# Reordering of the conv tiles within the SSM block schedule, and a fused Newton step in the layer norm

A Trainium2 kernel in raw Bass, reviewed for correctness before it was run.

## The reference

~~~python
import math
import jax, jax.numpy as jnp
from jax import lax
import numpy as np
D_MODEL = 1024
BATCH = 1
SEQ = 512
DEPTH = 1
MEM_LEN = 256
N_BRANCH = 3
CONV_WIDTH = D_MODEL // 2
CONV_TAPS = 3
SSM_WIDTH = D_MODEL // 2
SSM_GROUP = 16
SSM_GROUPS = SSM_WIDTH // SSM_GROUP
SSM_STATE = 64
XATTN_HEADS = 4
XATTN_HEAD_DIM = 128
XATTN_WIDTH = XATTN_HEADS * XATTN_HEAD_DIM
D_FF = 4 * D_MODEL
GATE_COLS = N_BRANCH * D_MODEL
IN_COLS = GATE_COLS + 3 * CONV_WIDTH + SSM_WIDTH + XATTN_WIDTH
ALPHA = (2.0 * DEPTH) ** 0.25
BETA = (8.0 * DEPTH) ** -0.25
LN_EPS = 1e-5
DT_MIN = 1e-3
DT_MAX = 1e-1
kernel_name = "hybrid_gated_conv_s5_xattn_deepnorm"
def layer_norm(x, g, b):
    xf = x.astype(jnp.float32)
    mu = jnp.mean(xf, axis=-1, keepdims=True)
    var = jnp.mean(jnp.square(xf - mu), axis=-1, keepdims=True)
    y = (xf - mu) * lax.rsqrt(var + LN_EPS) * g.astype(jnp.float32) + b.astype(jnp.float32)
    return y.astype(x.dtype)
def causal_dwconv(z, w):
    s = z.shape[1]
    zp = jnp.pad(z, ((0, 0), (CONV_TAPS - 1, 0), (0, 0)))
    y = w[0] * zp[:, 0:s]
    for k in range(1, CONV_TAPS):
        y = y + w[k] * zp[:, k:k + s]
    return y
def _complex_affine_combine(e1, e2):
    a1r, a1i, b1r, b1i = e1
    a2r, a2i, b2r, b2i = e2
    ar = a1r * a2r - a1i * a2i
    ai = a1r * a2i + a1i * a2r
    br = a2r * b1r - a2i * b1i + b2r
    bi = a2r * b1i + a2i * b1r + b2i
    return (ar, ai, br, bi)
def s5_mixer(u, lam_re, lam_im, log_dt, b_re, b_im, c_re, c_im, d_skip):
    bsz, s, _ = u.shape
    f32 = jnp.float32
    uf = u.astype(f32).reshape(bsz, s, SSM_GROUPS, SSM_GROUP)
    lr = lam_re.astype(f32)
    li = lam_im.astype(f32)
    dt = jnp.exp(log_dt.astype(f32))[:, None]
    mag = jnp.exp(lr * dt)
    abar_r = mag * jnp.cos(li * dt)
    abar_i = mag * jnp.sin(li * dt)
    den = lr * lr + li * li
    nr = abar_r - 1.0
    ni = abar_i
    kr = (nr * lr + ni * li) / den
    ki = (ni * lr - nr * li) / den
    br_ = b_re.astype(f32)
    bi_ = b_im.astype(f32)
    bbar_r = kr[..., None] * br_ - ki[..., None] * bi_
    bbar_i = kr[..., None] * bi_ + ki[..., None] * br_
    bu_r = jnp.einsum("bsgh,gph->bsgp", uf, bbar_r)
    bu_i = jnp.einsum("bsgh,gph->bsgp", uf, bbar_i)
    a_r = jnp.broadcast_to(abar_r, bu_r.shape)
    a_i = jnp.broadcast_to(abar_i, bu_r.shape)
    _, _, st_r, st_i = lax.associative_scan(_complex_affine_combine, (a_r, a_i, bu_r, bu_i), axis=1)
    y = (jnp.einsum("bsgp,ghp->bsgh", st_r, c_re.astype(f32))
         - jnp.einsum("bsgp,ghp->bsgh", st_i, c_im.astype(f32)))
    y = y.reshape(bsz, s, SSM_WIDTH) + d_skip.astype(f32) * uf.reshape(bsz, s, SSM_WIDTH)
    return y.astype(u.dtype)
def memory_cross_attention(q, mem, w_kv, w_xo):
    bsz, s, _ = q.shape
    kv = jnp.einsum("bmd,dn->bmn", mem, w_kv)
    k, v = jnp.split(kv, 2, axis=-1)
    qh = q.reshape(bsz, s, XATTN_HEADS, XATTN_HEAD_DIM)
    kh = k.reshape(bsz, -1, XATTN_HEADS, XATTN_HEAD_DIM)
    vh = v.reshape(bsz, -1, XATTN_HEADS, XATTN_HEAD_DIM)
    scores = jnp.einsum("bshd,bmhd->bhsm", qh, kh).astype(jnp.float32) * (XATTN_HEAD_DIM ** -0.5)
    probs = jax.nn.softmax(scores, axis=-1).astype(vh.dtype)
    o = jnp.einsum("bhsm,bmhd->bshd", probs, vh).reshape(bsz, s, XATTN_WIDTH)
    return jnp.einsum("bsc,cd->bsd", o, w_xo)
def setup_inputs(seed: int = 0) -> dict:
    key = jax.random.key(seed)
    ks = jax.random.split(key, 32)
    f32 = jnp.float32
    L, D = DEPTH, D_MODEL
    def nrm(k, shape, std):
        return jax.random.normal(k, shape, f32) * std
    x = jax.random.normal(ks[0], (BATCH, SEQ, D), f32)
    mem = jax.random.normal(ks[1], (BATCH, MEM_LEN, D), f32)
    w_in = nrm(ks[2], (L, D, IN_COLS), D ** -0.5)
    b_gate = nrm(ks[3], (L, GATE_COLS), 0.02)
    conv_w = nrm(ks[4], (L, CONV_TAPS, CONV_WIDTH), CONV_TAPS ** -0.5)
    w_conv_out = nrm(ks[5], (L, CONV_WIDTH, D), CONV_WIDTH ** -0.5)
    n_idx = jnp.arange(SSM_STATE, dtype=f32)
    ssm_lam_re = -0.5 + nrm(ks[6], (L, SSM_GROUPS, SSM_STATE), 0.01)
    ssm_lam_im = math.pi * n_idx + nrm(ks[7], (L, SSM_GROUPS, SSM_STATE), 0.01)
    ssm_log_dt = jax.random.uniform(ks[8], (L, SSM_GROUPS), f32, math.log(DT_MIN), math.log(DT_MAX))
    bstd = (2.0 * SSM_GROUP) ** -0.5
    ssm_b_re = nrm(ks[9], (L, SSM_GROUPS, SSM_STATE, SSM_GROUP), bstd)
    ssm_b_im = nrm(ks[10], (L, SSM_GROUPS, SSM_STATE, SSM_GROUP), bstd)
    cstd = (2.0 * SSM_STATE) ** -0.5
    ssm_c_re = nrm(ks[11], (L, SSM_GROUPS, SSM_GROUP, SSM_STATE), cstd)
    ssm_c_im = nrm(ks[12], (L, SSM_GROUPS, SSM_GROUP, SSM_STATE), cstd)
    ssm_d = nrm(ks[13], (L, SSM_WIDTH), 1.0)
    w_glu = nrm(ks[14], (L, SSM_WIDTH, 2 * D), SSM_WIDTH ** -0.5)
    w_k = nrm(ks[15], (L, D, XATTN_WIDTH), D ** -0.5)
    w_v = nrm(ks[16], (L, D, XATTN_WIDTH), BETA * D ** -0.5)
    w_kv = jnp.concatenate([w_k, w_v], axis=-1)
    w_xattn_out = nrm(ks[17], (L, XATTN_WIDTH, D), XATTN_WIDTH ** -0.5)
    w_out = nrm(ks[18], (L, D, D), BETA * D ** -0.5)
    ln1_g = 1.0 + nrm(ks[19], (L, D), 0.02)
    ln1_b = nrm(ks[20], (L, D), 0.02)
    w_up = nrm(ks[21], (L, D, D_FF), BETA * D ** -0.5)
    b_up = nrm(ks[22], (L, D_FF), 0.02)
    w_down = nrm(ks[23], (L, D_FF, D), BETA * D_FF ** -0.5)
    b_down = nrm(ks[24], (L, D), 0.02)
    ln2_g = 1.0 + nrm(ks[25], (L, D), 0.02)
    ln2_b = nrm(ks[26], (L, D), 0.02)
    return {"x": x, "mem": mem, "w_in": w_in, "b_gate": b_gate, "conv_w": conv_w,
            "w_conv_out": w_conv_out, "ssm_lam_re": ssm_lam_re, "ssm_lam_im": ssm_lam_im,
            "ssm_log_dt": ssm_log_dt, "ssm_b_re": ssm_b_re, "ssm_b_im": ssm_b_im,
            "ssm_c_re": ssm_c_re, "ssm_c_im": ssm_c_im, "ssm_d": ssm_d, "w_glu": w_glu,
            "w_kv": w_kv, "w_xattn_out": w_xattn_out, "w_out": w_out, "ln1_g": ln1_g,
            "ln1_b": ln1_b, "w_up": w_up, "b_up": b_up, "w_down": w_down, "b_down": b_down,
            "ln2_g": ln2_g, "ln2_b": ln2_b}
def reference(x, mem, w_in, b_gate, conv_w, w_conv_out, ssm_lam_re, ssm_lam_im, ssm_log_dt,
              ssm_b_re, ssm_b_im, ssm_c_re, ssm_c_im, ssm_d, w_glu, w_kv, w_xattn_out, w_out,
              ln1_g, ln1_b, w_up, b_up, w_down, b_down, ln2_g, ln2_b):
    bsz, s, d = x.shape
    splits = [GATE_COLS, GATE_COLS + 3 * CONV_WIDTH, GATE_COLS + 3 * CONV_WIDTH + SSM_WIDTH]
    for l in range(DEPTH):
        proj = jnp.einsum("bsd,dn->bsn", x, w_in[l])
        gate_pre, conv_in, u, q = jnp.split(proj, splits, axis=-1)
        gates = jax.nn.sigmoid(gate_pre + b_gate[l]).reshape(bsz, s, N_BRANCH, d)
        cb, cc, ch = jnp.split(conv_in, 3, axis=-1)
        y_a = jnp.einsum("bsc,cd->bsd", cb * causal_dwconv(cc * ch, conv_w[l]), w_conv_out[l])
        y_s = jax.nn.gelu(s5_mixer(u, ssm_lam_re[l], ssm_lam_im[l], ssm_log_dt[l], ssm_b_re[l],
                                   ssm_b_im[l], ssm_c_re[l], ssm_c_im[l], ssm_d[l]))
        glu_a, glu_b = jnp.split(jnp.einsum("bsc,cn->bsn", y_s, w_glu[l]), 2, axis=-1)
        y_b = glu_a * jax.nn.sigmoid(glu_b)
        y_c = memory_cross_attention(q, mem, w_kv[l], w_xattn_out[l])
        merged = gates[:, :, 0] * y_a + gates[:, :, 1] * y_b + gates[:, :, 2] * y_c
        x = layer_norm(ALPHA * x + jnp.einsum("bsd,de->bse", merged, w_out[l]), ln1_g[l], ln1_b[l])
        hdn = jnp.square(jax.nn.relu(jnp.einsum("bsd,df->bsf", x, w_up[l]) + b_up[l]))
        x = layer_norm(ALPHA * x + jnp.einsum("bsf,fd->bsd", hdn, w_down[l]) + b_down[l],
                       ln2_g[l], ln2_b[l])
    return x
_drawn_inputs = setup_inputs
def setup_inputs(seed=0):
    import zlib
    import numpy as np
    out = dict(_drawn_inputs(seed))
    spreads = {}
    factors = {'mem': 3.587,
     'b_gate': 8.0,
     'ssm_lam_re': 64.0,
     'ssm_lam_im': 64.0,
     'ssm_log_dt': 64.0,
     'ssm_b_re': 64.0,
     'ssm_b_im': 64.0,
     'ssm_c_re': 64.0,
     'ssm_c_im': 64.0,
     'w_kv': 3.24,
     'w_xattn_out': 3.472,
     'ln1_g': 7.688,
     'ln1_b': 7.938,
     'b_up': 6.91,
     'b_down': 50.357,
     'ln2_g': 22.319,
     'ln2_b': 22.109,
     'ssm_d': 3.602,
     'w_glu': 3.12}
    for name, (base, spread) in spreads.items():
        noise = np.random.default_rng([zlib.crc32(name.encode()), seed]).standard_normal(out[name].shape)
        drawn = base * np.exp(spread * noise) if base else spread * noise
        out[name] = __import__('jax').numpy.asarray(drawn.astype(out[name].dtype))
    for name, factor in factors.items():
        out[name] = (out[name] * factor).astype(out[name].dtype)
    return out
~~~

## The kernel before

This version passed the check below.

Parts that the change does not touch are left out, as marked.

~~~python
import math
from collections import namedtuple
from contextlib import ExitStack
import numpy as np
import concourse.bass as bass
from concourse import mybir
F32 = mybir.dt.float32
F32R = mybir.dt.float32r
I32 = mybir.dt.int32
ALU = mybir.AluOpType
ACT = mybir.ActivationFunctionType
AX = mybir.AxisListType
P = 128
S = 512
D = 1024
M = 256
KD = D // P
ST = S // P
MT = M // P
CW = D // 2
CT = CW // P
HEADS = CT
GROUPS, GCH, NST = 32, 16, 64
PAIRS = GROUPS // 2
L = 8
NCH = S // L
BLK = CT
BP = PAIRS // BLK
BG = 2 * BP
UNIT = 1024
RING, RING2, RAW2 = 5, 8, 4
ALPHA = 2.0 ** 0.25
EPS = 1e-5
SCALE = float(P) ** -0.5
GATE_COLS = 3 * D
CONV_COL, U_COL, Q_COL = GATE_COLS, GATE_COLS + 3 * CW, GATE_COLS + 4 * CW
LR, LI, LDT, BGATE, BUP, CONVW = 0, 16, 32, 48, 72, 104
N_VEC = CONVW + 3 * CT
STEPS = [("X", 0), ("X", 1), ("k", 0), ("k", 1), ("X", 2), ("dt", 0), ("k", 2), ("X", 3), ("prm", 0), ("k", 3), ("X", 4),
         ("split", 0), ("X", 5), ("C", 0), ("ssm", 0), ("v", 0), ("ssm", 1), ("v", 1), ("q", 0), ("ssm", 2), ("ssm", 3),
         ("q", 1), ("S", 0), ("q", 2), ("T", 0), ("S", 1), ("q", 3), ("O", 0), ("T", 1), ("S", 2), ("u", 0), ("O", 1), ("ssm", 4),
         ("T", 2), ("S", 3), ("u", 1), ("O", 2), ("ssm", 5), ("T", 3), ("u", 2), ("ssm", 6), ("O", 3), ("u", 3), ("c", 0),
         ("UT", 0), ("UT", 1), ("UT", 2), ("UT", 3), ("QT", 0), ("KM", 0), ("V", 0), ("c", 1), ("c", 2),
         ("Y", 0), ("QT", 1), ("KM", 1), ("V", 1), ("c", 3), ("YT", 0), ("c", 4), ("c", 5),
         ("Y", 1), ("QT", 2), ("KM", 2), ("V", 2), ("c", 6), ("YT", 1), ("c", 7), ("c", 8),
         ("Y", 2), ("QT", 3), ("KM", 3), ("V", 3), ("c", 9), ("YT", 2), ("c", 10), ("Y", 3), ("c", 11), ("YT", 3)]
TILES = [s for s in STEPS if s[0] in ("k", "v", "q", "u", "c")]
SPLIT_TILES = [s for s in TILES if s[0] in ("k", "v", "q")]
PRO_UNITS = []
for _s in TILES:
    if _s in (("v", 0), ("u", 0)):
        PRO_UNITS += [(_s[0], i) for i in range(4)]
    elif _s[0] not in "vu":
        PRO_UNITS.append(_s)
UNIT_OF = {s: n for n, s in enumerate(PRO_UNITS)}
N_PRO = len(PRO_UNITS)
N_TILES = {"k": CT, "v": MT, "q": HEADS, "u": 4, "c": 3 * CT}
MIX_UNITS = 5
OUT0 = N_PRO + MIX_UNITS * KD
FF0 = OUT0 + 8
QUARTERS, FQ_TILES, FQ_UNITS = 4, 8, 16
LEAD = 4
def row_of(step):
    return 4 * (step % 2) + 3 - step // 2
def units_after(step):
    kind, i = step
    if kind in "vu":
        return UNIT_OF[kind, 0] + (4 if i == N_TILES[kind] - 1 else 0)
    return UNIT_OF[step] + 1
def split_for(step):
    kind, i = step
    if kind in "vu" and i < N_TILES[kind] - 1:
        return UNIT_OF[kind, 0] + RING
    limit = N_PRO if STEPS.index(step) < STEPS.index(("KM", BLK - 1)) else N_PRO + RING
    return min(units_after(step) + (1 if kind == "k" else LEAD), limit)
def parts_before(step):
    return len([x for x in TILES[:TILES.index(step) + 1] if x[0] in "vu" and x[1] < N_TILES[x[0]] - 1])
def conv_part(n):
    ct, part = divmod(n, 3)
    return ct, part, CONV_COL + (CW, 2 * CW, 0)[part] + ct * P
MAGIC = 1.5 * 2.0 ** 23
LOG2E = 1.0 / math.log(2.0)
LN2_HI, LN2_LO = 0.693359375, math.log(2.0) - 0.693359375
TWO_PI_1 = 6.28125
TWO_PI_2 = round((2 * math.pi - TWO_PI_1) * 2 ** 19) / 2.0 ** 19
TWO_PI_3 = 2 * math.pi - TWO_PI_1 - TWO_PI_2
ANGLE_MAX = 1.0e5
N_TURNS = 7
DT, MAG, ANG, CANG, SIN, COS, T1, T2, T3, T4, KR, KI, RDEN, MAG8, PH = range(15)
PI_BELOW = 3.1415925
def place(nc, stack, plan, found):
    room = 0
    for item in plan:
        if isinstance(item, list):
            sizes = []
            for turn in item:
                with ExitStack() as inner:
                    sizes.append(place(nc, inner, turn, found))
            stack.enter_context(nc.sbuf_tensor(f"room{len(found)}", [P, max(sizes)], F32))
            room += max(sizes)
        else:
            name, dims, dt = item
            found[name] = stack.enter_context(nc.sbuf_tensor(name, [P, *dims], dt))
            room += int(np.prod(dims))
    return room
def f32(name, *dims):
    return name, dims, F32
def hi_lo(name, *dims):
    return [(name + "_hi", dims, F32R), (name + "_lo", dims, F32R)]
def buffers(nc, stack):
    attention = hi_lo("q", 2, S) + [f32("probs", ST, M)] + hi_lo("pT", MT, S)
    block_tables = [f32("Qr", BP, L, GCH), f32("Qi", BP, L, GCH), f32("W1r", BP, P), f32("W1i", BP, P),
                    f32("W3", BG, P), f32("SBr", BP, 2, NCH), f32("SBi", BP, 2, NCH), f32("vr", BP, NCH),
                    f32("vi", BP, NCH), f32("ta", BP, NCH), f32("tb", BP, NCH), f32("cc", S), f32("cy", S)]
    ssm = [f32("Br", PAIRS, GCH), f32("Bi", PAIRS, GCH),
           f32("CT", 2, PAIRS, GCH), f32("BDr", BP, 2, GCH), f32("BDi", BP, 2, GCH),
           f32("pwr", L + 1, PAIRS), f32("pwi", L + 1, PAIRS), f32("rvr", L, PAIRS), f32("rvi", L, PAIRS), f32("sm", 18, PAIRS), ("smi", (PAIRS,), I32),
           f32("Din", PAIRS), f32("patt", GCH), f32("DD", BP, GCH), f32("Pr", PAIRS, NCH),
           f32("Pi", PAIRS, NCH), f32("M8", BP, NCH), f32("CAr", 2, BP, L + 1, GCH),
           f32("CAi", 2, BP, L + 1, GCH), f32("Km", BP, P), f32("U8", GROUPS, NCH),
           f32("Yn", L, BP, GCH), f32("cz", S + 2 * NCH), f32("pool_tmp", 2, L + 1, GCH)]
    plan = [
        f32("ident", P), f32("prmT", N_VEC), f32("small", 64),
        *hi_lo("xT", KD, S),
        f32("raw", RING, UNIT), *hi_lo("w", RING, UNIT),
        [[*hi_lo("o", CT, S), [[*hi_lo("kT", HEADS, M), *hi_lo("v", MT, CW)], hi_lo("ys", CT, S)],
          [hi_lo("memT", KD, M), [f32("uN", GROUPS, 4, GCH)], hi_lo("z", CT, S)]],
         [*hi_lo("w2", RING2 - RING, UNIT), f32("ln1g", D), f32("ln1b", D), f32("ln2g", D), f32("ln2b", D),
          f32("bdown", D)]],
        [[[[f32("xs", MT + ST, D)], attention, block_tables], *ssm],
         [*hi_lo("m", KD, S), f32("sg", 4, S), f32("mm", 2, S), f32("x1b", D), f32("acc", ST, D)]],
    ]
    found = {}
    place(nc, stack, plan, found)
    return namedtuple("Buffers", found)(**found)
SEMAPHORES = """
    ident_ready zeros_ready bd_zero cz_zero dt_rows vec_in b_in c_in d_in
    rows_T rows_hi rows_lo vecs_T vecs_cols c_T c_cols
    w_hi_ready w_lo_ready w_used part_done pro_hi bank_out
    scores_done neg_max exps_done probs_norm probs_T pT_hi_ready pT_lo_ready o_done o_hi_ready o_lo_ready
    angles sines a_ready bbar powers phases turns ca_ready q_tab bd_ready
    qt_done w1_ready km_done km_ready v_done y_done sb_ready ut_done u8_ready gelu_done yt_done ys_hi_ready ys_lo_ready
    z_hi_ready z_lo_ready
    ya_done ga_done gates_out merged merge_chain m_lo_ready
    acc_in vecs_in rows_done rows_free var_ready sd_ready x1_ready x1_T x1T_hi x1T_lo acc_ready
    up_free sq_ready h_hi_ready h_lo_ready y_ready
    dve_chain dve_stats pool_chain
""".split()
def build(nc, x, mem, w_in, b_gate, conv_w, w_conv_out, lam_re, lam_im, log_dt, b_re, b_im, c_re, c_im,
          ssm_d, w_glu, w_kv, w_xo, w_out, ln1_g, ln1_b, w_up, b_up, w_down, b_down, ln2_g, ln2_b, out):
    with ExitStack() as stack:
        t = buffers(nc, stack)
        banks = [stack.enter_context(nc.psum_tensor(f"bank{i}", [P, S], F32)) for i in range(8)]
        s = namedtuple("Semaphores", SEMAPHORES)(*[stack.enter_context(nc.semaphore(n)) for n in SEMAPHORES])
        def several(name, n):
            return [stack.enter_context(nc.semaphore(f"{name}{i}")) for i in range(n)]
        rows_in = several("rows_in", MT + ST)
        raw_pro, raw_mix, raw_late = several("raw_pro", RING), several("raw_mix", RING), several("raw_late", RAW2)
        w3_in = several("w3_in", BLK)
        out_in = several("out_in", ST)
        rmax, nmax, rsum, rinv = (t.small[:, 4 * i:4 * i + 4] for i in range(4))
        bn6 = t.small[:, 16:28]
        mv, ve, sd, ry, rt = t.small[:, 28:30], t.small[:, 30:31], t.small[:, 31:32], t.small[:, 32:33], t.small[:, 33:34]
        x_rows = x.rearrange("b (k t a) d -> (b t) a k d", t=ST, a=2)
        mem_rows = mem.rearrange("b (t p) d -> (b t) p d", p=P)
        out_rows = out.rearrange("b (k t a) d -> (b t) a k d", t=ST, a=2)
        ktiles = {k: w[0].rearrange("(t p) n -> p t n", p=P) for k, w in (
            ("in", w_in), ("kv", w_kv), ("conv", w_conv_out), ("xo", w_xo), ("glu", w_glu), ("out", w_out),
            ("up", w_up), ("down", w_down))}
        def pro_slot(n):
            return (n - N_PRO) % RING
        def split_slot(k):
            if k < RING:
                return t.w_hi[:, k, :], t.w_lo[:, k, :]
            return t.w2_hi[:, k - RING, :], t.w2_lo[:, k - RING, :]
        def tile_of(slot, i):
            hi, lo = split_slot(slot)
            return hi[:, i * P:(i + 1) * P], lo[:, i * P:(i + 1) * P]
        def half_of(slot, i):
            hi, lo = split_slot(slot)
            return hi[:, i * S:(i + 1) * S], lo[:, i * S:(i + 1) * S]
        prm = t.Yn[:, 0:2].rearrange("p j q c -> p (j q c)")
        ldt = t.Yn[:, 2, 0, 0:2]
        c_rows = t.Km
        def x1_slot(st):
            return t.mm[:].rearrange("p a n -> p (a n)") if st % 2 == 0 else t.x1b[:]
        def gate_bank(k):
            return (k + 1) % 3
        def mm3(ps, lhs, rhs, first, last):
            nc.tensor.matmul(ps, lhs[0], rhs[0], start=first, stop=False)
            nc.tensor.matmul(ps, lhs[0], rhs[1], start=False, stop=False)
            return nc.tensor.matmul(ps, lhs[1], rhs[0], start=False, stop=last)
        block = stack.enter_context(nc.Block())
        @block.sync
        def _(sp):
            def load_rows(r):
                src = mem_rows[r] if r < MT else x_rows[r - MT]
                sp.dma_start(t.xs[:, r, :], src).then_inc(rows_in[r], 16)
            def load_pro(n):
                kind, i = PRO_UNITS[n]
                if n >= RING:
                    sp.wait_ge(s.w_lo_ready, n - RING + 1)
                if kind == "v":
                    src = ktiles["kv"][:, 2 * i:2 * i + 2, CW:2 * CW]
                elif kind == "u":
                    src = ktiles["in"][:, 2 * i:2 * i + 2, U_COL:U_COL + CW]
                elif kind == "k":
                    src = ktiles["kv"][:, :, i * P:(i + 1) * P]
                else:
                    col = Q_COL + i * P if kind == "q" else conv_part(i)[2]
                    src = ktiles["in"][:, :, col:col + P]
                dst = t.raw[:, pro_slot(n), :].rearrange("p (t n) -> p t n", t=src.shape[1])
                sp.dma_start(dst, src).then_inc(raw_pro[pro_slot(n)], 16)
            load_rows(0)
# ... lines 215 to 223 left out
            def shift_kernel(b):
# ... lines 225 to 228 left out
                for step in range(L):
                    for g in range(2):
                        sp.dma_start(t.W3[row_of(step) * GCH:(row_of(step) + 1) * GCH, g * BP:(g + 1) * BP, step * GCH:P],
                                     t.Km[g * GCH:(g + 1) * GCH, :, 0:(L - step) * GCH]).then_inc(w3_in[b], 16)
            at = [split_for([x for x in STEPS[:STEPS.index(("KM", b))] if x in TILES][-1]) + RING - 1 for b in range(BLK)]
            blocks = 0
            for n in range(4, N_PRO):
# ... lines 236 to 414 left out
        def _(pe):
# ... lines 416 to 420 left out
            for kind, i in STEPS:
# ... lines 422 to 491 left out
                elif kind == "O":
# ... lines 493 to 498 left out
                    last.then_inc(s.o_done, 1)
                elif kind == "UT":
                    pe.wait_ge(s.bank_out, TILES.index(("u", 3)) + 1)
                    for g in range(BG):
# ... lines 503 to 505 left out
                    last.then_inc(s.ut_done, 1)
                elif kind == "YT":
                    pe.wait_ge(s.gelu_done, i + 1)
                    pe.wait_ge(s.km_ready, min(i + 2, BLK))
# ... lines 510 to 515 left out
                    last.then_inc(s.yt_done, 1)
                elif kind == "QT":
                    pe.wait_ge(s.q_tab, 2 * i + 2)
                    if i == 0:
# ... lines 520 to 522 left out
                    for c, tab in enumerate((t.Qr, t.Qi)):
# ... lines 524 to 526 left out
                        last.then_inc(s.qt_done, 1)
                elif kind == "KM":
                    pe.wait_ge(s.bd_ready, i + 1)
                    pe.wait_ge(s.ca_ready, 2 * i + 2)
# ... lines 531 to 668 left out
        def _(act):
# ... lines 670 to 680 left out
            for kind, i in STEPS:
# ... lines 682 to 726 left out
                elif kind == "O":
                    act.wait_ge(s.o_done, i + 1)
                    act.activation(t.o_hi[:, i, :], banks[7][:, :], ACT.Copy).then_inc(s.o_hi_ready, 1)
                elif kind == "UT":
                    act.wait_ge(s.ut_done, i + 1)
                    act.activation(t.U8[:, i * BG:(i + 1) * BG, :].rearrange("p g k -> p (g k)"), banks[3 + i][:, :],
                                   ACT.Copy).then_inc(s.u8_ready, 1)
                elif kind == "QT":
                    for c, dst in enumerate((t.W1r, t.W1i)):
                        act.wait_ge(s.qt_done, 2 * i + c + 1)
                        act.activation(dst[:].rearrange("p q n -> p (q n)"), banks[3 + c][:, :], ACT.Copy).then_inc(s.w1_ready, 1)
                elif kind == "Y":
# ... lines 739 to 741 left out
                    act.activation(t.Yn[:].rearrange("p j q c -> p q j c"), banks[7][:, :].rearrange("p (q j c) -> p q j c", q=BP, c=GCH),
                                   ACT.Gelu_apprx_tanh).then_inc(s.gelu_done, 1)
                elif kind == "YT":
                    act.wait_ge(s.yt_done, i + 1)
                    act.activation(t.ys_hi[:, i, :], banks[5][:, :], ACT.Copy).then_inc(s.ys_hi_ready, 1)
# ... lines 747 to 777 left out
            def sqrt_var(n):
                act.wait_ge(s.var_ready, n + 1)
                act.activation(sd, ve, ACT.Sqrt).then_inc(s.sd_ready, 1)
            def hi_x1(st):
                for h in range(2):
# ... lines 783 to 818 left out
        def _(dve):
# ... lines 820 to 947 left out
                for g in range(2):
                    h = slice(g * NST, (g + 1) * NST)
                    link(dve.tensor_tensor(t.SBr[h, :, g, 1:NCH], t.vr[h, :, 0:NCH - 1], t.vi[h, :, 0:NCH - 1], ALU.subtract))
                link(dve.tensor_tensor(t.vr[:], t.tb[:], pr, ALU.mult))
                link(dve.tensor_tensor(t.vi[:], t.ta[:], pi, ALU.mult))
                h = slice(0, NST)
                link(dve.scalar_tensor_tensor(t.SBi[h, :, 0, 1:NCH], t.vr[h, :, 0:NCH - 1], -1.0, t.vi[h, :, 0:NCH - 1],
                                              ALU.mult, ALU.subtract))
                h = slice(NST, P)
                dve.scalar_tensor_tensor(t.SBi[h, :, 1, 1:NCH], t.vr[h, :, 0:NCH - 1], -1.0, t.vi[h, :, 0:NCH - 1],
                                         ALU.mult, ALU.subtract).then_inc(s.sb_ready, 1)
            dve.memset(t.cz[:, 0:2 * NCH], 0.0).then_inc(s.cz_zero, 1)
            for kind, i in STEPS:
                if (kind, i) in TILES:
                    idx = TILES.index((kind, i))
                    ps = banks[(idx + 2) % 3]
                    lo_pro(split_for((kind, i)))
                if kind == "split":
                    lo_pro(split_for(("v", 0)))
                elif kind == "X":
                    for h in range(2):
                        g = 2 * i + h
                        dve.wait_ge(s.rows_hi, g + 1)
                        hi, lo, c = (t.memT_hi, t.memT_lo, i) if i < MT else (t.xT_hi, t.xT_lo, i - MT)
                        at = (slice(None), slice(4 * h, 4 * h + 4), slice(c * P, (c + 1) * P))
                        dve.tensor_tensor(lo[at], banks[3 + g % 3][:, :].rearrange("p (k n) -> p k n", n=P), as_f32(hi[at]),
                                          ALU.subtract).then_inc(s.rows_lo, 1)
                elif kind == "dt":
                    dve.wait_ge(s.vec_in, 9 * 16)
                    rows = slice(LDT, LDT + PAIRS)
                    dve.tensor_copy(prm[rows, :].rearrange("p (g n) -> p g n", g=2),
                                    ldt[rows, :].unsqueeze(2).broadcast_to([PAIRS, 2, NST])).then_inc(s.dt_rows, 1)
                elif kind == "prm":
                    dve.wait_ge(s.vecs_T, 1)
                    dve.tensor_copy(t.prmT[:], banks[7][:, 0:N_VEC]).then_inc(s.vecs_cols, 1)
                elif kind == "C":
                    dve.wait_ge(s.c_T, 1)
                    dve.tensor_copy(t.CT[:].rearrange("p a q c -> p (a q c)"), banks[6][:, :]).then_inc(s.c_cols, 1)
                elif kind == "ssm":
                    ssm_stages[i]()
                elif kind in ("k", "v", "q"):
                    dve.wait_ge(s.pro_hi, SPLIT_TILES.index((kind, i)) + 1)
                    hi, lo, at, n = {"k": (t.kT_hi, t.kT_lo, i, M), "v": (t.v_hi, t.v_lo, i, CW),
                                     "q": (t.q_hi, t.q_lo, i % 2, S)}[kind]
                    dve.tensor_tensor(lo[:, at, :], ps[:, 0:n], as_f32(hi[:, at, :]), ALU.subtract).then_inc(s.bank_out, 1)
                elif kind == "S":
                    for b in range(2):
                        dve.wait_ge(s.scores_done, 2 * i + b + 1)
                        two = slice(2 * b, 2 * b + 2)
                        if i:
                            dve.wait_ge(s.exps_done, 4 * i)
                        link(dve.tensor_reduce(rmax[:, two], banks[3 + b][:, :].rearrange("p (a m) -> p a m", m=M),
                                               axis=AX.X, op=ALU.max))
                        dve.tensor_scalar(nmax[:, two], rmax[:, two], -SCALE, None, ALU.mult).then_inc(s.neg_max, 1)
                    dve.wait_ge(s.exps_done, 4 * i + 4)
                    link(dve.reciprocal(rinv, rsum))
                    for st in range(ST):
                        last = dve.tensor_scalar(t.probs[:, st, :], t.probs[:, st, :], rinv[:, st:st + 1], None, ALU.mult)
                        if st < ST - 1:
                            link(last)
                    last.then_inc(s.probs_norm, 1)
                elif kind == "T":
                    for mt in range(MT):
                        dve.wait_ge(s.pT_hi_ready, 2 * i + mt + 1)
                        dve.tensor_tensor(t.pT_lo[:, mt, :], banks[5 + mt][:, :], as_f32(t.pT_hi[:, mt, :]),
                                          ALU.subtract).then_inc(s.pT_lo_ready, 1)
                elif kind == "O":
                    dve.wait_ge(s.o_hi_ready, i + 1)
                    dve.tensor_tensor(t.o_lo[:, i, :], banks[7][:, :], as_f32(t.o_hi[:, i, :]), ALU.subtract).then_inc(s.o_lo_ready, 1)
                elif kind == "u":
                    if i < N_TILES["u"] - 1:
                        dve.wait_ge(s.part_done, parts_before((kind, i)))
                    else:
                        dve.wait_ge(s.w_used, units_after((kind, i)))
                    dve.tensor_copy(t.uN[:, :, 3 - i, :], ps[:, :].rearrange("p (g c) -> p g c", c=GCH)).then_inc(s.bank_out, 1)
                elif kind == "KM":
                    dve.wait_ge(s.km_done, i + 1)
                    if i:
                        dve.wait_ge(w3_in[i - 1], 2 * L * 16)
                    rows = slice(0, 2 * GCH)
                    ps = banks[5][rows, :].rearrange("p (q n) -> p q n", n=P)
                    dims = [2 * GCH, BP, GCH]
                    link(dve.tensor_tensor(t.DD[rows], t.Din[rows, i * BP:(i + 1) * BP].unsqueeze(2).broadcast_to(dims),
                                           t.patt[rows, :].unsqueeze(1).broadcast_to(dims), ALU.mult))
                    link(dve.tensor_tensor(t.Km[rows, :, 0:GCH], ps[:, :, 0:GCH], t.DD[rows], ALU.add))
                    dve.tensor_copy(t.Km[rows, :, GCH:P], ps[:, :, GCH:P]).then_inc(s.km_ready, 1)
                elif kind == "V":
                    scan_block(i)
                    if i + 1 < BLK:
                        diagonal(i + 1)
                elif kind == "YT":
                    dve.wait_ge(s.ys_hi_ready, i + 1)
                    dve.tensor_tensor(t.ys_lo[:, i, :], banks[5][:, :], as_f32(t.ys_hi[:, i, :]), ALU.subtract).then_inc(s.ys_lo_ready, 1)
                elif kind == "c":
                    ct, part, _ = conv_part(i)
                    dve.wait_ge(s.w_used, units_after((kind, i)))
                    tap = [t.prmT[:, CONVW + k * CT + ct:CONVW + k * CT + ct + 1] for k in range(3)]
                    if part == 0:
                        if ct == 0:
                            dve.wait_ge(s.o_done, HEADS)
                        dve.tensor_copy(t.cc[:], ps[:, :]).then_inc(s.bank_out, 1)
                        dve.wait_ge(s.bank_out, idx + 1)
                    elif part == 1:
                        if ct == 0:
                            dve.wait_ge(s.cz_zero, 1)
                        dve.tensor_tensor(t.cz[:, 2 * NCH:], ps[:, :], t.cc[:], ALU.mult).then_inc(s.bank_out, 1)
                        dve.wait_ge(s.bank_out, idx + 1)
                        link(dve.tensor_copy(t.cz[:, 0:2 * NCH].rearrange("p (j k) -> p j k", j=2)[:, :, 1:NCH],
                                             t.cz[:, S:S + 2 * NCH].rearrange("p (j k) -> p j k", j=2)[:, :, 0:NCH - 1]))
                        link(dve.tensor_scalar(t.cy[:], t.cz[:, 0:S], tap[0], None, ALU.mult))
                        link(dve.scalar_tensor_tensor(t.cy[:], t.cz[:, NCH:S + NCH], tap[1], t.cy[:], ALU.mult, ALU.add))
                        link(dve.scalar_tensor_tensor(t.cy[:], t.cz[:, 2 * NCH:], tap[2], t.cy[:], ALU.mult, ALU.add))
                    else:
                        dve.tensor_tensor(t.cc[:], ps[:, :], t.cy[:], ALU.mult).then_inc(s.bank_out, 1)
                        dve.wait_ge(s.bank_out, idx + 1)
                        dve.wait_ge(s.z_hi_ready, ct + 1)
                        dve.tensor_tensor(t.z_lo[:, ct, :], t.cc[:], as_f32(t.z_hi[:, ct, :]), ALU.subtract).then_inc(s.z_lo_ready, 1)
            lo_pro(N_PRO + RING)
            def merge_round(i, between=lambda: None):
                sg = t.sg
                m, v = t.mm[:, 0, :], t.mm[:, 1, :]
                def chain(k):
                    dve.wait_ge(s.merge_chain, i * 3 + k)
                dve.wait_ge(s.ya_done, i + 1)
                dve.wait_ge(s.gates_out, i * 4 + 1)
                dve.tensor_tensor(m, banks[3][:, :], sg[:, 0, :], ALU.mult).then_inc(s.bank_out, 1)
                dve.wait_ge(s.w_used, i * MIX_UNITS + (N_PRO + 4))
                dve.wait_ge(s.gates_out, i * 4 + 3)
                dve.tensor_tensor(v, banks[4][:, :], sg[:, 2, :], ALU.mult).then_inc(s.bank_out, 1)
                dve.wait_ge(s.bank_out, i * 3 + (len(TILES) + 2))
                dve.tensor_tensor(m, m, v, ALU.add).then_inc(s.merge_chain, 1)
                chain(1)
                between()
                dve.wait_ge(s.ga_done, i + 1)
                dve.tensor_tensor(v, banks[5][:, :], sg[:, 1, :], ALU.mult).then_inc(s.bank_out, 1)
                dve.wait_ge(s.bank_out, i * 3 + (len(TILES) + 3))
                dve.wait_ge(s.gates_out, i * 4 + 4)
                dve.tensor_tensor(v, v, sg[:, 3, :], ALU.mult).then_inc(s.merged, 1)
                dve.wait_ge(s.merged, i + 1)
                dve.tensor_tensor(m, m, v, ALU.add).then_inc(s.merge_chain, 1)
                chain(2)
                hi, lo = t.m_hi[:, bass.ds(i, 1), :], t.m_lo[:, bass.ds(i, 1), :]
                m3 = t.mm[:, 0:1, :]
                dve.tensor_copy(hi, m3).then_inc(s.merge_chain, 1)
                chain(3)
                dve.tensor_tensor(lo, m3, as_f32(hi), ALU.subtract).then_inc(s.m_lo_ready, 1)
                dve.wait_ge(s.m_lo_ready, i + 1)
            def lo_unit(slot, raw_slot, count):
                dve.wait_ge(s.w_hi_ready, count)
                hi, lo = split_slot(slot)
                dve.tensor_tensor(lo, t.raw[:, raw_slot, :], as_f32(hi), ALU.subtract).then_inc(s.w_lo_ready, 1)
            with dve.Fori(0, KD - 1) as i:
                for k in range(MIX_UNITS):
                    lo_unit(k, k, i * MIX_UNITS + (N_PRO + MIX_UNITS + k + 1))
                merge_round(i)
            for k in range(3):
                lo_unit(k, k, OUT0 + k + 1)
            merge_round(KD - 1, lambda: lo_unit(3, 3, OUT0 + 4))
            for k in range(4, RING2):
                lo_unit(k, k % RAW2, OUT0 + k + 1)
            def half_stats(st, h):
                dve.bn_stats(bn6[:, 6 * h:6 * h + 6], t.acc[:, st, h * S:(h + 1) * S]).then_inc(s.dve_stats, 1)
            def norm(n, st, gain, shift, dst, done):
                row = t.acc[:, st, :]
                dve.wait_ge(s.dve_stats, 2 * n + 2)
                link(dve.bn_aggr(mv, bn6))
                dve.tensor_scalar(ve, mv[:, 1:2], EPS, None, ALU.add).then_inc(s.var_ready, 1)
                link(dve.scalar_tensor_tensor(dst, row, mv[:, 0:1], gain[:], ALU.subtract, ALU.mult))
                dve.wait_ge(s.sd_ready, n + 1)
                link(dve.reciprocal(ry, sd))
                link(dve.tensor_tensor(rt, ry, ry, ALU.mult))
                link(dve.tensor_tensor(rt, rt, ve, ALU.mult))
                link(dve.tensor_scalar(rt, rt, -0.5, 1.5, ALU.mult, ALU.add))
                link(dve.tensor_tensor(ry, ry, rt, ALU.mult))
                for h in range(2):
                    half = slice(h * S, (h + 1) * S)
                    dve.scalar_tensor_tensor(dst[:, half], dst[:, half], ry, shift[:, half], ALU.mult, ALU.add).then_inc(done, 1)
            def lo_x1(st):
                for h in range(2):
                    dve.wait_ge(s.x1T_hi, 2 * st + h + 1)
                    at = (slice(None), slice(4 * h, 4 * h + 4), slice(st * P, (st + 1) * P))
                    dve.tensor_tensor(t.xT_lo[at], banks[2 * st + h][:, :].rearrange("p (k n) -> p k n", n=P),
                                      as_f32(t.xT_hi[at]), ALU.subtract).then_inc(s.x1T_lo, 1)
            dve.wait_ge(s.acc_in, ST * 16)
            dve.wait_ge(s.vecs_in, 5 * 16)
            order = [(0, 0), (1, 0), (0, 1), (1, 1), (2, 0), (2, 1), (3, 0), (3, 1)]
            for n, (st, dh) in enumerate(order):
                if st < ST - 1:
                    dve.wait_ge(s.rows_done, n + 1)
                else:
                    dve.wait_ge(s.w_used, OUT0 + 4 * (dh + 1))
                row = t.acc[:, st, dh * S:(dh + 1) * S]
                dve.scalar_tensor_tensor(row, row, ALPHA, banks[2 * st + dh][:, :], ALU.mult, ALU.add).then_inc(s.rows_free, 1)
                if st >= 2:
                    dve.wait_ge(s.rows_free, n + 1)
                    half_stats(st, dh)
                if dh == 0:
                    continue
                if st < 2:
                    dve.wait_ge(s.rows_free, n + 1)
                    for h in range(2):
                        half_stats(st, h)
                if st >= 2:
                    dve.wait_ge(s.acc_ready, st - 1)
                    dve.wait_ge(s.x1_T, 2 * (st - 1))
                norm(st, st, t.ln1g, t.ln1b, x1_slot(st), s.x1_ready)
                if st == ST - 1:
                    lo_unit(2, 2, FF0 + 3)
                if st:
                    lo_x1(st - 1)
                if st == 2:
                    lo_unit(0, 0, FF0 + 1)
                    lo_unit(1, 1, FF0 + 2)
            lo_unit(3, 3, FF0 + 4)
            lo_x1(ST - 1)
            for k in range(4, 8):
                lo_unit(k, k % RAW2, FF0 + k + 1)
            dve.wait_ge(s.acc_ready, ST)
            def up_tiles(q):
                for r in range(FQ_TILES):
                    dve.wait_ge(s.sq_ready, q * FQ_TILES + (r + 1))
                    sq = t.sg[:, 2 + r % 2, :]
                    dve.tensor_copy(t.m_hi[:, r, :], sq).then_inc(s.h_hi_ready, 1)
                    dve.wait_ge(s.h_hi_ready, q * FQ_TILES + (r + 1))
                    dve.tensor_tensor(t.m_lo[:, r, :], sq, as_f32(t.m_hi[:, r, :]), ALU.subtract).then_inc(s.h_lo_ready, 1)
                    lo_unit(r, r % RAW2, q * FQ_UNITS + (FF0 + FQ_TILES + r + 1))
            def add_rows(q, step):
                st, dh = divmod(step, 2)
                if st < ST - 1:
                    dve.wait_ge(s.rows_done, q * 6 + (6 + step + 1))
                else:
                    dve.wait_ge(s.w_used, q * FQ_UNITS + (FF0 + FQ_TILES + 4 * (dh + 1)))
                row = t.acc[:, st, dh * S:(dh + 1) * S]
                dve.tensor_tensor(row, banks[step][:, :], row, ALU.add).then_inc(s.rows_free, 1)
            with dve.Fori(0, QUARTERS - 1) as q:
                up_tiles(q)
                for step in range(8):
                    add_rows(q, step)
                    if step >= 6:
                        for k in range(4):
                            u = 4 * (step - 6) + k
                            lo_unit(u, u % RAW2, q * FQ_UNITS + (FF0 + FQ_UNITS + u + 1))
            up_tiles(QUARTERS - 1)
            for st in range(ST):
                for dh in range(2):
                    add_rows(QUARTERS - 1, 2 * st + dh)
                    dve.wait_ge(s.rows_free, 8 * QUARTERS + 2 * st + dh + 1)
                    half_stats(st, dh)
                norm(ST + st, st, t.ln2g, t.ln2b, t.acc[:, st, :], s.y_ready)
def kernel(x, mem, w_in, b_gate, conv_w, w_conv_out, ssm_lam_re, ssm_lam_im, ssm_log_dt, ssm_b_re, ssm_b_im,
           ssm_c_re, ssm_c_im, ssm_d, w_glu, w_kv, w_xattn_out, w_out, ln1_g, ln1_b, w_up, b_up, w_down, b_down,
           ln2_g, ln2_b):
    import concourse.bacc as bacc
    from concourse.bass_utils import run_bass_kernel_spmd
    given = dict(x=x, mem=mem, w_in=w_in, b_gate=b_gate, conv_w=conv_w, w_conv_out=w_conv_out, lam_re=ssm_lam_re,
                 lam_im=ssm_lam_im, log_dt=ssm_log_dt, b_re=ssm_b_re, b_im=ssm_b_im, c_re=ssm_c_re, c_im=ssm_c_im,
                 ssm_d=ssm_d, w_glu=w_glu, w_kv=w_kv, w_xo=w_xattn_out, w_out=w_out, ln1_g=ln1_g, ln1_b=ln1_b,
                 w_up=w_up, b_up=b_up, w_down=w_down, b_down=b_down, ln2_g=ln2_g, ln2_b=ln2_b)
    nc = bacc.Bacc("TRN2", target_bir_lowering=False, num_devices=1)
    arrays, aps = {}, {}
    for name, value in given.items():
        arrays[f"in_{name}"] = np.ascontiguousarray(value)
        aps[name] = nc.dram_tensor(f"in_{name}", value.shape, F32, kind="ExternalInput").ap()
    out = nc.dram_tensor("out", x.shape, F32, kind="ExternalOutput").ap()
    build(nc, **aps, out=out)
    result = run_bass_kernel_spmd(nc, [arrays], core_ids=[0])
    return result.results[0]["out"]
~~~

## The change

The prologue schedule moves conv tile 3 ahead of `("Y", 0)` and conv tile 4 ahead of `("YT", 0)`. PE and DVE then have dense projection work while the first block's shifted kernel and gelu are still pending. In `norm`, the two small multiplies that form `ry*ry*ve` become one `scalar_tensor_tensor`, which removes one linked DVE instruction per row tile. The results should stay the same.

~~~diff
--- before.py
+++ after.py
@@ -39,10 +39,10 @@
 STEPS = [("X", 0), ("X", 1), ("k", 0), ("k", 1), ("X", 2), ("dt", 0), ("k", 2), ("X", 3), ("prm", 0), ("k", 3), ("X", 4),
          ("split", 0), ("X", 5), ("C", 0), ("ssm", 0), ("v", 0), ("ssm", 1), ("v", 1), ("q", 0), ("ssm", 2), ("ssm", 3),
          ("q", 1), ("S", 0), ("q", 2), ("T", 0), ("S", 1), ("q", 3), ("O", 0), ("T", 1), ("S", 2), ("u", 0), ("O", 1), ("ssm", 4),
          ("T", 2), ("S", 3), ("u", 1), ("O", 2), ("ssm", 5), ("T", 3), ("u", 2), ("ssm", 6), ("O", 3), ("u", 3), ("c", 0),
-         ("UT", 0), ("UT", 1), ("UT", 2), ("UT", 3), ("QT", 0), ("KM", 0), ("V", 0), ("c", 1), ("c", 2),
-         ("Y", 0), ("QT", 1), ("KM", 1), ("V", 1), ("c", 3), ("YT", 0), ("c", 4), ("c", 5),
+         ("UT", 0), ("UT", 1), ("UT", 2), ("UT", 3), ("QT", 0), ("KM", 0), ("V", 0), ("c", 1), ("c", 2), ("c", 3),
+         ("Y", 0), ("QT", 1), ("KM", 1), ("V", 1), ("c", 4), ("YT", 0), ("c", 5),
          ("Y", 1), ("QT", 2), ("KM", 2), ("V", 2), ("c", 6), ("YT", 1), ("c", 7), ("c", 8),
          ("Y", 2), ("QT", 3), ("KM", 3), ("V", 3), ("c", 9), ("YT", 2), ("c", 10), ("Y", 3), ("c", 11), ("YT", 3)]
 TILES = [s for s in STEPS if s[0] in ("k", "v", "q", "u", "c")]
 SPLIT_TILES = [s for s in TILES if s[0] in ("k", "v", "q")]
@@ -1114,10 +1114,9 @@
                 dve.tensor_scalar(ve, mv[:, 1:2], EPS, None, ALU.add).then_inc(s.var_ready, 1)
                 link(dve.scalar_tensor_tensor(dst, row, mv[:, 0:1], gain[:], ALU.subtract, ALU.mult))
                 dve.wait_ge(s.sd_ready, n + 1)
                 link(dve.reciprocal(ry, sd))
-                link(dve.tensor_tensor(rt, ry, ry, ALU.mult))
-                link(dve.tensor_tensor(rt, rt, ve, ALU.mult))
+                link(dve.scalar_tensor_tensor(rt, ry, ry, ve, ALU.mult, ALU.mult))
                 link(dve.tensor_scalar(rt, rt, -0.5, 1.5, ALU.mult, ALU.add))
                 link(dve.tensor_tensor(ry, ry, rt, ALU.mult))
                 for h in range(2):
                     half = slice(h * S, (h + 1) * S)
~~~

## The check

The check is the build for the chip, then a run in the instruction-level simulator with its race detector on. The run must end, and the outputs must be finite and agree with the reference within bounds. The ways it can end:

A. it passes
B. a data race: two accesses to the same memory (SBUF, PSUM or DRAM) that nothing orders, a PSUM bank conflict among them
C. a semaphore race: a wait that different increments can meet, or an increment or clear that is not ordered with a wait and can change what the wait sees
D. deadlock or hang: instructions wait on each other for ever, whether the build finds the cycle, the simulator stops, or the run times out
E. NaN or inf turns up in an output or on the way
F. wrong values: finite, but they differ from the reference by more than the check allows
G. a read of memory that was never written or still holds another tile's data, or an access out of bounds
H. the build refuses the kernel: no space, an operand or instruction that the hardware rules do not allow, or a check of the builder such as low-precision accumulation
I. the chip stops the program with an error

## The review, before the run

**Tile numbering.** The c tiles keep their relative order, so `TILES`, `UNIT_OF`, the banks `(idx + 2) % 3` and the `bank_out` thresholds do not change. N_PRO is 4+4+4+4+12 = 28, and `split_for(c3)` is still min(20+4, 28) = 24. The limit test against `("KM", 3)` gives the same answer for c3, c4 and c5.

**Sync queue.** One derived number moves: `at[1]` uses the last tile before `("KM", 1)`, which was c2 and is now c3.
- `at` goes from 25, 27, 30, 32 to 25, 28, 30, 32, so block 1 leaves `range(4, N_PRO)` and falls on the first mix unit.
- Blocks 2 and 3 were already past 27, so the left-out code after the loop must already place their shifts. The `blocks = 0` counter suggests it does so generally.
- If load 28 follows the ring rule, it needs `w_lo_ready >= 24`. DVE reaches that in `lo_pro(split_for(c3))`, which now precedes KM1.
- Units 26 and 27 need 22 and 23, supplied at c1 and c2. No wait cycle appears, and KM2's wait on `w3_in[1]` is still met before it is needed.

**Other engines.** The visible PE, ACT and DVE loops walk the same `STEPS`. A deadlock would need c3 to wait on Y0 through V1, or c4 to wait on YT0.
- c3 on DVE waits only for splits and `w_used` 20, and c4 needs cc and cz.
- YT0 still follows KM1, so `km_ready >= 2` is reachable on bank 5. KM2 still follows YT0.
- c tiles use banks 0–2. The visible SSM steps use banks 3 and up.

**`t.cc`.** This place deserves the least trust.
- c2 ends with `dve.tensor_tensor(t.z_lo[:, ct, :], t.cc[:], ...)`, which increments `z_lo_ready`. DVE does not wait on that semaphore.
- c3 then runs `dve.tensor_copy(t.cc[:], ps[:, :])`. Formerly KM1 and V1, with linked instructions, lay between. Now only `lo_pro(24)`, which splits unit 23, and a `w_used` wait do.
- ACT's read of cc is closed by `dve.wait_ge(s.z_hi_ready, ct + 1)`, and c2's own write is closed by its `bank_out` wait.
- What remains is a write after a read on one in-order engine. The Trainium skill's VectorE page reports stale data for a same-engine read after write, and says the next op does not start until the pipe empties. That makes this direction safe on the machine.
- A detector that demanded a semaphore here would report it. `dve.wait_ge(s.m_lo_ready, i + 1)` at the end of `merge_round` shows the author sometimes waits in this case. The write of `ry` in the next `norm` has no direct wait on the earlier reads, but it does have linked instructions between.

**cc across V1.** c3's cc is live until c4, across KM1 and V1. c0's cc was already live across KM0 and V0, and the visible part of `scan_block` touches vr, vi, ta, tb, SBr and SBi, not cc. cz and cy are linked before reuse. z over uN is unchanged, because c2 still follows UT on PE.

**Norm.** `scalar_tensor_tensor(rt, ry, ry, ve, ALU.mult, ALU.mult)` computes (ry·ry)·ve, with the operand order of the other calls.
- ry is linked before the read. ve is ordered through `var_ready`, ACT, then `sd_ready`.
- Operands are [P,1] fp32 from partition 0, so there is no quadrant or dtype issue.
- `link` appears to number `dve_chain` itself, and `norm` is called only from unrolled code, so one fewer increment shifts nothing.
- The product order is the same as before, so no visible numeric change arises. Nothing new is read uninitialised, and no buffer changes size.

Chances: A 0.61, B 0.23, C 0.02, D 0.08, E 0.01, F 0.02, G 0.01, H 0.01, I 0.01.

Forecast: A

## The result

The version failed with a data race.

~~~text
RaceCondition: Single-core race (core 0)
WRITE(cc) without proper synchronization with prior op READ(cc) which is DVE instruction #205, but this WRITE is only synchronized with DVE instructions through #204.
Prior Instruction I-4731 : DVE TensorTensor wait:S[z_hi_ready]>=1 out=[dt.float32r@z_lo_set:[[2048, 128], [1, 512]]] in=[dt.float32@cc_set:[[512, 128], [1, 512]], dt.float32@z_hi_set:[[2048, 128], [1, 512]]] op=AluOpType.subtract  update:S[z_lo_ready]++1
Current Instruction I-4735 : DVE TensorCopy wait:S[w_used]>=20 out=[dt.float32@cc_set:[[512, 128], [1, 512]]] in=[dt.float32@bank1_set:[[512, 128], [1, 512]]]  update:S[bank_out]++1
~~~

## The repair

A later version passed the same check. Against the failing version:

~~~diff
--- before.py
+++ after.py
@@ -1039,18 +1039,20 @@
                     dve.wait_ge(s.ys_hi_ready, i + 1)
                     dve.tensor_tensor(t.ys_lo[:, i, :], banks[5][:, :], as_f32(t.ys_hi[:, i, :]), ALU.subtract).then_inc(s.ys_lo_ready, 1)
                 elif kind == "c":
                     ct, part, _ = conv_part(i)
                     dve.wait_ge(s.w_used, units_after((kind, i)))
                     tap = [t.prmT[:, CONVW + k * CT + ct:CONVW + k * CT + ct + 1] for k in range(3)]
                     if part == 0:
                         if ct == 0:
                             dve.wait_ge(s.o_done, HEADS)
+                        else:
+                            dve.wait_ge(s.z_lo_ready, ct)
                         dve.tensor_copy(t.cc[:], ps[:, :]).then_inc(s.bank_out, 1)
                         dve.wait_ge(s.bank_out, idx + 1)
                     elif part == 1:
                         if ct == 0:
                             dve.wait_ge(s.cz_zero, 1)
                         dve.tensor_tensor(t.cz[:, 2 * NCH:], ps[:, :], t.cc[:], ALU.mult).then_inc(s.bank_out, 1)
                         dve.wait_ge(s.bank_out, idx + 1)
                         link(dve.tensor_copy(t.cz[:, 0:2 * NCH].rearrange("p (j k) -> p j k", j=2)[:, :, 1:NCH],
                                              t.cz[:, S:S + 2 * NCH].rearrange("p (j k) -> p j k", j=2)[:, :, 0:NCH - 1]))
~~~

## Why

The fault is a write after a read of `t.cc` on the vector engine, with no wait between the two that covers the read. The new `STEPS` line places `("c", 3)` directly after `("c", 2)`.

The message can be matched to tiles by counting. `TILES` has 4 k, 2 v, 4 q and 4 u entries before the c tiles, so c3 has `idx` 17 and uses `banks[(17 + 2) % 3]`, which is bank1. Its prologue unit is 19, because units 0–15 serve k, v, q and u and c0 to c2 take 16 to 18. Its wait is therefore `w_used` ≥ 20. These are the bank and the wait of I-4735, so the write is c3's `dve.tensor_copy(t.cc[:], ps[:, :])`. I-4731 waits for `z_hi_ready` ≥ 1, which is `ct` 0. It is c2's `dve.tensor_tensor(t.z_lo[:, ct, :], t.cc[:], ...)`.

In c2, DVE runs in this order:
1. It writes cc with the product of `ps` and `t.cy` and increments `bank_out`.
2. It waits with `dve.wait_ge(s.bank_out, idx + 1)`, that is ≥ 17.
3. It waits for `z_hi_ready`.
4. It reads cc into `z_lo` and increments `z_lo_ready`.

The wait in step 2 covers the product, the last visible DVE compute instruction before the read. That fits "synchronized with DVE instructions through #204", with the read as #205. No visible DVE line waits on `z_lo_ready`. What follows is c3's `lo_pro(24)`, whose body is left out, the `w_used` wait, and the copy. The message shows that none of it covers #205.

The old order was c2, Y0, QT1, KM1, V1, c3. On DVE, KM1 and V1 contain instructions wrapped in `link`, issued after the read. The body of `link` is left out, but the name and its use on dependent steps indicate a self-wait through `dve_chain`. The detector speaks of synchronization "through" an instruction number, so a wait on a later DVE instruction covers an earlier read too. The old order thus ordered cc by accident of placement.

Only one of the three group boundaries lost this. c5 to c6 still has KM2 and V2 between, and c8 to c9 still has KM3 and V3.

The repair adds `dve.wait_ge(s.z_lo_ready, ct)` in the `else` branch for part 0. At c3 `ct` is 1, and the first increment of `z_lo_ready` comes from the very read in question. At c6 and c9 the waits are 2 and 3, met by the subtracts of c5 and c8. The producer precedes the waiter in DVE order, and its only visible outside dependency, `z_hi_ready`, was already waited for. The wait therefore adds no visible cycle.

It is a real ordering of reader before writer, and it no longer depends on which steps lie between. It cures the missing order rather than hiding the report. The waits at c6 and c9 were not needed for this message.

The fused `scalar_tensor_tensor` in `norm` has nothing to do with the fault. Neither does the shift of `at[1]` on the sync queue. Both are unchanged in the version that passed, so that run also clears the rest of the new step order.

The evidence does not settle exactly what `lo_pro` and `link` emit, or that #204 is the product. Restoring the old order would also remove the report, since that version passed, but it would leave the hidden dependence.

## On a chip

Harm on the chip is doubtful and not shown: both instructions run in order on DVE and walk cc in the same unit-step order, so the later write would have to overtake the earlier reads. The VectorE page measures stale results only for a same-engine read after write, says the drain is no data-visibility fence, and says a next op that is not held starts earlier, so it does not prove this direction safe. No chip run is shown.

## The review in hindsight

The review named the exact cause and chose another letter. It picked `t.cc` as the place to trust least, saw that DVE never waits on `z_lo_ready`, saw that KM1 and V1 no longer lay between, and even wrote "A detector that demanded a semaphore here would report it."

The step that went wrong is "That makes this direction safe on the machine." The check includes a race detector, so safety by engine order was the wrong question. The support was also thin: the VectorE page adds that an op that is not held starts earlier.

The visible code could have tipped the choice, though the body of `lo_pro` is left out. The review cited `dve.wait_ge(s.m_lo_ready, i + 1)` but read it as something the author does only sometimes. In `merge_round`, that wait stands just after DVE's last read of `t.mm` and before the next trip overwrites it, so it guards exactly a write after a read on one engine. Its counterexample, `ry` in `norm`, has linked instructions between, which is precisely what the move took away from cc.

Its clearance of the sync queue, the wait cycles and the fused norm step held up: the repaired version keeps the new step order and the fused step, and it passed.

## What to carry to other kernels

When steps are reordered within one engine's stream, list each buffer that loses steps between its last read and its next write, and find the wait that orders its last read before its next write. Here the check reported a write after a read on the same engine that no wait covered, so program order alone does not close the suspicion. Prefer a wait on the reader's own semaphore to a wait that merely happens to lie between.
